# A change to a kernel

A Trainium2 kernel in Tile for eight cores. Each change is traced through the code before it is run; then its result is given, and at the end why.

## The inputs

From the reference program:

~~~python
D_MODEL = 1024
BATCH = 1
SEQ = 1024
DEPTH = 2
GRID_W = 64
CTX_LEN = 256
EPS = 1e-6
ROPE_BASE = 10000.0
Q_BLOCK = 128
MLA_HEADS = 8
MLA_NOPE = 64
MLA_ROPE = 32
MLA_V = 64
Q_LORA = 256
KV_LORA = 128
MLA_WIDTH = MLA_HEADS * MLA_V
LRU_HEADS = 4
LRU_WIDTH = 256
LRU_BLOCK = LRU_WIDTH // LRU_HEADS
CONV_W = 4
LRU_C = 8.0
SGU_GROUPS = 4
SGU_WIDTH = 256
SGU_GROUP_DIM = SGU_WIDTH // SGU_GROUPS
CHUNK = 128
MIX_WIDTH = MLA_WIDTH + LRU_WIDTH + SGU_WIDTH
IN_SIZES = (Q_LORA, KV_LORA, MLA_ROPE, LRU_WIDTH, LRU_WIDTH, SGU_WIDTH, SGU_WIDTH)
IN_WIDTH = sum(IN_SIZES)
IN_SPLITS = tuple(int(s) for s in np.cumsum(IN_SIZES)[:-1])
D_FF_RAW = -(-8 * D_MODEL // 3)
D_FF = (D_FF_RAW + 255) // 256 * 256
kernel_name = 'hybrid_mla_rglru_sgu_dit_block'
F32 = jnp.float32
~~~

The reference program's inputs, by name, type and shape, before any split over the cores:

~~~text
x: bfloat16 [1, 1024, 1024]
c: bfloat16 [1, 1024]
ctx: bfloat16 [1, 256, 1024]
c_ctx: bfloat16 [1024]
norm1: bfloat16 [2, 1024]
norm2: bfloat16 [2, 1024]
w_ada: bfloat16 [2, 1024, 6144]
b_ada: bfloat16 [2, 6144]
w_in: bfloat16 [2, 1024, 1440]
q_a_norm: bfloat16 [2, 256]
w_q_b: bfloat16 [2, 256, 768]
kv_a_norm: bfloat16 [2, 128]
w_kv_b: bfloat16 [2, 128, 1024]
conv_w: bfloat16 [2, 4, 256]
conv_b: bfloat16 [2, 256]
lru_w_r: bfloat16 [2, 2, 4, 64, 64]
lru_b_r: bfloat16 [2, 2, 256]
lru_w_i: bfloat16 [2, 2, 4, 64, 64]
lru_b_i: bfloat16 [2, 2, 256]
lru_lam: bfloat16 [2, 2, 256]
sgu_norm: bfloat16 [2, 256]
sgu_w: bfloat16 [2, 4, 128, 128]
sgu_b: bfloat16 [2, 4, 128]
out_norm: bfloat16 [2, 1024]
w_out: bfloat16 [2, 1024, 1024]
w_ffn_in: bfloat16 [2, 1024, 5632]
w_ffn_out: bfloat16 [2, 2816, 1024]
final_norm: bfloat16 [1024]
~~~

## The kernel

This version passes the check below. Parts that the changes do not touch are left out, as marked.

~~~python
import numpy as np
import concourse.bass as bass
from concourse import mybir
SYNC = mybir.DependencyInfo(mybir.DependencyClass.Sync, mybir.DependencyReason.DATA)
F32 = mybir.dt.float32
BF = mybir.dt.bfloat16
HF = mybir.dt.float16
AF = mybir.ActivationFunctionType
OP = mybir.AluOpType
AX = mybir.AxisListType
CORES = ("core_a", "core_b", "hbm")
EPS = 1e-6
NC_ = 32
NX = 128
T = NC_ + NX
CONVW = 163
# ... lines 17 to 22 left out
def _rope_tables():
    half = 16
    t = np.arange(1024)
    row = (t // 64).astype(np.float32)
    col = (t % 64).astype(np.float32)
    freq = (10000.0 ** (-np.arange(0, half, 2, dtype=np.float32) / half)).astype(np.float32)
# ... lines 29 to 35 stand in the diff
    groups = [list(range(8))]
    pid = nc.partition_id()
    rope_d = nc.inline_tensor(_rope_tables(), name="rope_tab")
    id_d = nc.inline_tensor(np.eye(128, dtype=np.float32), name="ident_tab")
    from contextlib import ExitStack
    es = ExitStack()
    es.enter_context(tc.manual_schedule(engines={mybir.EngineType.Activation}))
    pool = lambda name, bufs=1: es.enter_context(tc.sbuf_pool(name=name, bufs=bufs))
    const = pool("const")
    wts = pool("wts")
    chunks = pool("chunks", 14)
# ... lines 47 to 54 stand in the diff
        if len(bulk_hist) >= 3:
            tc.add_manual_dep(d.ins, bulk_hist[-3].ins.name, SYNC, reason="few loads in flight")
        if after is not None:
            tc.add_manual_dep(d.ins, after.ins.name, SYNC, reason="message first")
        bulk_hist.append(d)
        return d
    vec0 = const.tile([32, 128], BF, name="vec0")
    nc.scalar.dma_start(out=vec0[0:8, :], in_=ins["c"][:, :].rearrange("o (n p) -> (o n) p", p=128))
    nc.sync.dma_start(out=vec0[8:16, :], in_=ins["c_ctx"][:].rearrange("(n p) -> n p", p=128))
    ident_f = const.tile([128, 128], F32, name="ident_f")
    nc.gpsimd.dma_start(out=ident_f[:], in_=id_d[:, :])
    def load_ada(l):
        wa = []
        for q in range(3):
            ch = chunks.tile([128, 8, 256], BF, name="fin_t", tag="fin")
# ... lines 70 to 80 left out
    cch = act.tile([128, 1024], BF, name="cch", tag="asq")
# ... lines 82 to 84 left out
    for name, n in (("kv_a_norm", 1), ("q_a_norm", 2), ("conv_w", 8), ("conv_b", 2), ("lru_b_r", 4), ("lru_b_i", 4),
                    ("lru_lam", 4), ("sgu_norm", 2), ("norm2", 8), ("out_norm", 8)):
        ap = ins[name]
        if len(ap.shape) == 3:
            src = ap[:, :, :].rearrange("l a (n p) -> (l a n) p", p=128)
        else:
            src = ap[:, :].rearrange("l (n p) -> (l n) p", p=128)
# ... lines 92 to 95 left out
    nc.gpsimd.dma_start(out=vecs[r:r + 8, :], in_=ins["final_norm"][:].rearrange("(n p) -> n p", p=128))
    col["final_norm", 0] = r
    col["norm1", 0], col["norm1", 1] = 94 + 16, 94 + 24
    ropet = const.tile([96, 2, T], F32, name="ropet")
    nc.vector.memset(ropet[:], 0.0)
# ... lines 101 to 124 stand in the diff
                for d in range(2):
                    nc.sync.dma_start(
                        out=bd[64 * hf:64 * hf + 64, gi, d, :, 64 * hf:64 * hf + 64],
# ... lines 128 to 140 stand in the diff
            bulk(ch[:], ins["w_out"][l, :, 256 * j:256 * (j + 1)].rearrange("(k p) f -> p k f", p=128))
# ... lines 142 to 147 stand in the diff
            for hlf in range(2):
                ch = chunks.tile([128, 8, 256], BF, name="fin_t", tag="fin")
                bulk(ch[:], ins["w_ffn_in"][l, :, 2816 * hlf + 256 * j:2816 * hlf + 256 * (j + 1)].rearrange("(k p) f -> p k f", p=128))
                pair.append(ch)
            w["fin"].append(pair)
        w["fout"] = []
        for j in range(4):
            parts = []
            for k0, k1 in ((0, 8), (8, 16), (16, 22)):
                fo = chunks.tile([128, k1 - k0, 256], BF, name="fout_t", tag="fin")
                bulk(fo[:], ins["w_ffn_out"][l, 128 * k0:128 * k1, 256 * j:256 * (j + 1)].rearrange("(k p) f -> p k f", p=128))
                parts += [fo[:, k, :] for k in range(k1 - k0)]
            w["fout"].append(parts)
        return w
    ident_b = const.tile([128, 128], BF, name="ident_b")
# ... lines 163 to 168 stand in the diff
    two = const.tile([128, 1], F32, name="two")
    nc.vector.memset(two[:], 2.0)
    mhalf = const.tile([128, 4], F32, name="mhalf")
    nc.vector.memset(mhalf[:], -0.5)
    ones = {}
    for dim in (1024, 512, 256, 128):
        o = const.tile([128, 128], BF, name=f"ones{dim}")
        nc.gpsimd.memset(o[:], 1.0 / dim)
        ones[dim] = o
    cps = ps.tile([128, 32], BF, name="cps", tag="mm")
# ... lines 179 to 184 stand in the diff
    nc.vector.tensor_copy(colv[:, 94:126], cps[:])
    def C(name, l, i=0):
        k = col[name, l] + i
        return colv[:, k:k + 1]
    mods = []
    def modulation(l):
        mine = act.tile([2, 768], HF, name="ada_mine", tag="ada_mine")
# ... lines 192 to 203 left out
        with tc.collective(replica_groups=groups, shared_outs=[every[:]], sems=1) as cc:
            (recv,) = cc.sems
            inc = cc.remote_dma_broadcast_einops(every[:].rearrange("p r a b -> p r (a b)"), msnd[:].rearrange("p a b -> p (a b)"),
                                                 remote_sem=recv, repeat="R p f -> S p R f")
            trig = cc.last_trigger
            cc.wait_inc(recv, inc, acquire=[every[:]])
# ... lines 210 to 264 left out
    def norm_mod(src, n, ni, l, segs, dst, tg, xn=None):
# ... lines 266 to 272 left out
        for hlf in range(2):
            s = slice(4 * hlf, 4 * hlf + 4)
            nc.vector.tensor_tensor(xn[:, s, :], src[:, s, :], rs[:].unsqueeze(1).to_broadcast([128, 4, n]), OP.mult)
            for k in range(4 * hlf, 4 * hlf + 4):
                for c0, c1, w_ in segs:
                    a = ab[:, ni, w_, k:k + 1]
                    b = mod[:, w_, 3 * ni, k:k + 1]
                    if c1 - c0 >= 128:
# ... lines 281 to 290 stand in the diff
    nc.gpsimd.memset(SA[:], 0.0)
    SB = const.tile([128, 4, 17], F32, name="SB")
    nc.gpsimd.memset(SB[:], 0.0)
    SCALE = 1.0 / float(np.sqrt(96.0))
    def layer(l, w):
        last = l == 1
        mod, ab = mods[l]
# ... lines 298 to 326 stand in the diff
            p = (pp or ps).tile([128, T - n0], F32, name="proj_ps", tag=tag)
            wt, off = win[c0]
# ... lines 329 to 400 stand in the diff
            cps_ = ps.tile([128, 8, 128], BF, name="cc_ps", tag="mm")
            for k in range(8):
                nc.tensor.transpose(cps_[:, k, :], cch[:, 128 * k:128 * (k + 1)], ident_b[:])
            nc.vector.tensor_copy(ccT, cps_[:])
# ... lines 405 to 408 left out
        def spatial_in(h_ap):
# ... lines 410 to 417 left out
            nc.vector.tensor_reduce(gs[:], gq[:], AX.X, OP.add)
            nc.vector.tensor_scalar(gs[:], gs[:], 1.0 / 64, EPS, OP.mult, OP.add)
            nc.gpsimd.tensor_tensor(gs[:], gs[:], mhalf[:], OP.pow)
            vg = rot.tile([128, 4, 64], HF, name="vg", tag="vg")
            nc.vector.tensor_tensor(vg[:], gv[:], gs[:].unsqueeze(2).to_broadcast([128, 4, 64]), OP.mult)
            return vg
        vgx = spatial_in(lambda k: hT[:, k, NC_:])
        for t in range(2):
# ... lines 426 to 436 stand in the diff
        for vg, ws, bs, c0, n in parts:
            for t in range(2):
                p = ps.tile([128, n], F32, name="sgu_ps", tag="mm")
                for gg in range(2):
                    g = 2 * t + gg
                    nc.tensor.matmul(p[64 * gg:64 * gg + 64, :], vg[:, g, :], ws[:, g, :], start=True, stop=True)
                tmp = rot.tile([128, 128], F32, name="sgt", tag="sgt")
                nc.vector.scalar_tensor_tensor(tmp[:, 0:n], p[:], C("sgu_norm", l, t), bs[:, t, :], OP.mult, OP.add)
                nc.vector.tensor_tensor(sp[:, t, c0:c0 + n], tmp[:, 0:n], su[:, t, c0:c0 + n], OP.mult)
        yT = act.tile([128, 8, NQ], HF, name="yT", tag="yT")
        def merge2(src, row, name):
            s2 = act.tile([128, 2, NQ], BF, name="m2sq", tag="m2sq" + name)
            nc.vector.tensor_tensor(s2[:], src[:], src[:], OP.mult)
# ... lines 450 to 456 stand in the diff
            nc.vector.tensor_copy(lo, hv[:, bass.ds(pid, 1), t, :, 1:3].rearrange("p o s e -> p (o s) e"))
            nc.vector.tensor_copy(xe[:, t, 34:35], hv[:, bass.ds(pid + 2, 1), t, 0, 0:1].rearrange("p o e -> p (o e)"))
# ... lines 459 to 469 stand in the diff
        tnh = act.tile([128, 4, CONVW], F32, name="tnh", tag="tnh")
        for d in range(2):
            for t in range(2):
                p = ps.tile([128, 2, CONVW], F32, name="gate_ps", tag="mm")
                for gi in range(2):
                    nc.tensor.matmul(p[:, gi, :], w["bd"][:, gi, d, t, :], xc[:, t, :], start=True, stop=True)
# ... lines 476 to 480 left out
        set_a()
        for dt in range(4):
            nc.scalar.activation(aT[:, dt, :], tri[:, 0, dt, :], AF.Exp, bias=sp4n[:, l, dt:dt + 1], scale=sp4n[:, l, dt:dt + 1])
        l2 = act.tile([128, 4, CONVW], F32, name="l2", tag="hl")
        xcf = xc[:].rearrange("p t c -> p (t c)")
        for d in range(2):
            i_ = tri[:, 1, 2 * d:2 * d + 2, :].rearrange("p t c -> p (t c)")
# ... lines 488 to 500 stand in the diff
        for s, (c0, c1) in enumerate(SEG):
            nc.vector.tensor_reduce(lsum[:, s, :], tri[:, 0, :, c0:c1], AX.X, OP.add)
            nc.vector.scalar_tensor_tensor(lsum[:, s, :], lsum[:, s, :], float(c1 - c0), sp4n[:, l, :], OP.add, OP.mult)
        nc.scalar.activation(summ[:, 0, :, :], lsum[:], AF.Exp)
        def scan(dt, s, o, init):
            c0, c1 = SEG[s]
            a_, b_ = aT[:, dt, c0:c1], bT[:, dt, c0:c1]
            if dt >= 2:
                a_, b_, o = a_[:, ::-1], b_[:, ::-1], o[:, ::-1]
# ... lines 510 to 514 left out
        for s, (c0, c1) in enumerate(SEG):
# ... lines 516 to 522 left out
        with tc.collective(replica_groups=groups, shared_outs=[sall[:]], sems=1) as cc:
            (recv,) = cc.sems
            inc = cc.remote_dma_broadcast_einops(sall[:], ssnd[:], remote_sem=recv, repeat="R p f -> S p R f")
            cc.wait_inc(recv, inc, acquire=[sall[:]])
# ... lines 527 to 529 left out
        for ab_, S_ in enumerate((SA, SB)):
            for s in range(2):
                f_ = S_[:, 0:2, 1 + 8 * s:9 + 8 * s]
                nc.vector.tensor_copy(f_, gps[:, :, ab_, s, 0:2].rearrange("p r d -> p d r"))
                b_ = S_[:, 2:4, 1 + 8 * s:9 + 8 * s]
                nc.vector.tensor_copy(b_[:, :, ::-1], gps[:, :, ab_, s, 2:4].rearrange("p r d -> p d r"))
        pre = act.tile([128, 4, 17], F32, name="pre", tag="pre")
        nc.vector.tensor_tensor_scan(pre[:].rearrange("p a b -> p (a b)"), SA[:].rearrange("p a b -> p (a b)"),
                                     SB[:].rearrange("p a b -> p (a b)"), 0.0, OP.mult, OP.add)
        car = act.tile([128, 4, 2], F32, name="car", tag="car")
        pv = pre[:, :, 0:16].rearrange("p d (s r) -> p d s r", r=8)
        nc.vector.tensor_copy(car[:, 0:2, :], pv[:, 0:2, :, bass.ds(pid, 1)].rearrange("p d s o -> p d (s o)"))
        nc.vector.tensor_copy(car[:, 2:4, :], pv[:, 2:4, :, bass.ds(7 - pid, 1)].rearrange("p d s o -> p d (s o)"))
        hh = act.tile([128, 4, NQ], F32, name="hh", tag="tnh")
        for dt in range(4):
# ... lines 545 to 638 stand in the diff
            sq = act.tile([128, 512], F32, name="asq", tag="asq")
            asum = rot.tile([128, 1], F32, name="asum", tag="asum")
            nc.scalar.activation(sq[0:n, :], af, AF.Square, accum_out=asum[0:n, :])
            nc.vector.tensor_scalar(asum[0:n, :], asum[0:n, :], 1.0 / 512, EPS, OP.mult, OP.add)
            nc.gpsimd.tensor_tensor(asum[0:n, :], asum[0:n, :], mhalf[0:n, 0:1], OP.pow)
            an = rot.tile([128, 512], HF, name="an", tag="an")
# ... lines 645 to 658 left out
        if l == 0:
            every1, _ = modulation(1)
# ... lines 661 to 663 left out
        for j in range(22):
            p = ps.tile([128, 2, NQ], F32, name="ff_ps", tag="mm")
            for u in range(2):
                ch = w["fin"][j // 2][u]
                for k in range(8):
                    nc.tensor.matmul(p[:, u, :], ch[:, k, 128 * (j % 2):128 * (j % 2) + 128], h2[:, k, :], start=(k == 0), stop=(k == 7))
            sg = rot.tile([128, NQ], F32, name="sg", tag="sg")
# ... lines 671 to 675 left out
        for m in range(8):
            p = ps.tile([128, NQ], F32, name="fo_ps", tag="mm")
            for j in range(22):
                nc.tensor.matmul(p[:], w["fout"][m // 2][j][:, 128 * (m % 2):128 * (m % 2) + 128], ga[:, j, :], start=(j == 0), stop=(j == 21))
            for c0, c1, w_ in segs:
                nc.vector.scalar_tensor_tensor(xT[:, m, c0:c1], p[:, c0 - Q0:c1 - Q0], mod[:, w_, 5, m:m + 1], xT[:, m, c0:c1], OP.mult, OP.add)
# ... lines 682 to 687 stand in the diff
    xf = xT[:, :, NC_:]
    sq = act.tile([128, 8, 128], BF, name="fsq", tag="sqm")
    nc.scalar.activation(sq[:, 0:4, :], xf[:, 0:4, :], AF.Square)
    nc.vector.tensor_tensor(sq[:, 4:8, :], xf[:, 4:8, :], xf[:, 4:8, :], OP.mult)
    rs = rstd_of(sq, 8, 1024, 128, "f")
    fin = act.tile([128, 8, 128], BF, name="fin_o", tag="xnm")
    for k in range(8):
        nc.vector.scalar_tensor_tensor(fin[:, k, :], xf[:, k, :], C("final_norm", 0, k), rs[:], OP.mult, OP.mult)
    fps = ps.tile([128, 8, 128], BF, name="fps", tag="mm")
    for k in range(8):
# ... lines 698 to 707 stand in the diff
~~~

## The check

Each version is built for the chip and then run in the instruction-level simulator with its race detector on. The run must end, and the outputs must be finite and agree with the reference within bounds. A version can fail by a data race, a semaphore race, a deadlock, NaN or inf, wrong values, a read of memory that it has not written, or a refusal by the build. The simulator fills memory that was never written with NaN and refuses most reads of bytes that still belong to an earlier tile. Tile gives a tile its slot at its first write; tiles of one tag take their slots in the order in which the code first writes them, while other ready work may be reordered; a deadlock over slots is found when the kernel is built.

## Change 1, to the kernel above

~~~diff
--- before.py
+++ after.py
@@ -29,7 +29,8 @@
     ar = row[:, None] * freq
     ac = col[:, None] * freq
     ang = np.concatenate([ar, ar, ac, ac], axis=-1).astype(np.float32)
-    return np.ascontiguousarray(np.stack([np.cos(ang).T, np.sin(ang).T], axis=1)).astype(np.float32)
+    sign = np.tile(np.concatenate([-np.ones(8), np.ones(8)]), 2)
+    return np.ascontiguousarray(np.stack([np.cos(ang).T, (np.sin(ang) * sign).T], axis=1)).astype(np.float32)
 def kernel(tc, ins, outs):
     nc = tc.nc
     out = outs[0]
@@ -47,8 +48,9 @@
     act = pool("act")
     rot = pool("rot", 2)
     rot3 = pool("rot3", 3)
-    ps = es.enter_context(tc.psum_pool(name="ps", bufs=4))
+    ps = es.enter_context(tc.psum_pool(name="ps", bufs=3))
     ps2 = es.enter_context(tc.psum_pool(name="ps2", bufs=2))
+    ps3 = es.enter_context(tc.psum_pool(name="ps3", bufs=1))
     bulk_hist = []
     def bulk(out, in_, after=None):
         d = nc.sync.dma_start(out=out, in_=in_)
@@ -101,24 +103,15 @@
     for p0 in (0, 64):
         nc.gpsimd.dma_start(out=ropet[p0:p0 + 32, :, NC_:], in_=rope_d[:, :, bass.ds(pid * 128, 128)])
         nc.vector.memset(ropet[p0:p0 + 32, 0:1, 0:NC_], 1.0)
-    def load_weights(l, after=None):
-        w = {}
-        w["in"] = {}
-        for n_, (c0, c1) in enumerate(((256, 416), (416, 672), (0, 256), (1184, 1440), (672, 928), (928, 1184))):
-            ch = chunks.tile([128, 8, c1 - c0], BF, name="win_t", tag="fin")
-            bulk(ch[:], ins["w_in"][l, :, c0:c1].rearrange("(k p) f -> p k f", p=128), after if n_ >= 2 else None)
-            for c in range(c0, c1, 32):
-                w["in"][c] = (ch, c - c0)
-            if n_ == 2:
-                w["q"] = wts.tile([128, 2, 768], BF, name="w_q_t", tag="w_q")
-                bulk(w["q"][:], ins["w_q_b"][l, :, :].rearrange("(k p) f -> p k f", p=128))
-                w["kv"] = wts.tile([128, 1024], BF, name="w_kv_t", tag="w_kv")
-                bulk(w["kv"][:], ins["w_kv_b"][l, :, :])
-        if l == 0:
-            bulk(cch[:], ins["ctx"][0, bass.ds((pid // 4) * 128, 128), :])
-        w["sg"] = wts.tile([128, 4, 128], BF, name="w_sg_t", tag="w_sg")
+    def small_weights(l, w):
+        w["q"] = wts.tile([128, 2, 768], BF, name=f"w_q{l}")
+        bulk(w["q"][:], ins["w_q_b"][l, :, :].rearrange("(k p) f -> p k f", p=128))
+        w["kv"] = wts.tile([128, 1024], BF, name=f"w_kv{l}")
+        bulk(w["kv"][:], ins["w_kv_b"][l, :, :])
+    def small_weights2(l, w):
+        w["sg"] = wts.tile([128, 4, 128], BF, name=f"w_sg{l}")
         nc.sync.dma_start(out=w["sg"][:], in_=ins["sgu_w"][l, :, :, :].rearrange("g p q -> p g q"))
-        bd = wts.tile([128, 2, 2, 2, 128], BF, name="bd_t", tag="bd")
+        bd = wts.tile([128, 2, 2, 2, 128], BF, name=f"bd{l}")
         nc.gpsimd.memset(bd[:], 0.0)
         for gi, nm in enumerate(("lru_w_r", "lru_w_i")):
             for hf in range(2):
@@ -128,13 +121,78 @@
                         in_=ins[nm][l, d, :, :, :].rearrange("(t f) i j -> f i t j", f=2)[hf],
                     )
         w["bd"] = bd
-        bsb = wts.tile([128, 2, 128], BF, name="bsb_t", tag="bsb")
+        bsb = wts.tile([128, 2, 128], BF, name=f"bsb{l}")
         for g in range(4):
             nc.sync.dma_start(
                 out=bsb[64 * (g % 2):64 * (g % 2) + 64, g // 2, :],
                 in_=ins["sgu_b"][l, g:g + 1, :].to_broadcast([64, 128]),
             )
         w["bsb"] = bsb
+    def swap_halves(dst, src):
+        for s_ in range(2):
+            nc.gpsimd.tensor_copy(dst[..., s_, :], src[..., 1 - s_, :])
+    def prepare_key(l, w):
+        wch, o = w["in"][384]
+        wkr = wts.tile([128, 8, 2, 96], BF, name=f"wkr{l}", tag="wkr")
+        nc.gpsimd.memset(wkr[:], 0.0)
+        src = wch[:, :, o:o + 32]
+        for p0 in (0, 64):
+            nc.gpsimd.tensor_copy(wkr[:, :, 0, p0:p0 + 32], src)
+            for b_ in range(2):
+                swap_halves(wkr[:, :, 1, p0 + 16 * b_:p0 + 16 * b_ + 16].rearrange("p k (s e) -> p k s e", s=2),
+                            src[:, :, 16 * b_:16 * b_ + 16].rearrange("p k (s e) -> p k s e", s=2))
+        w["kr"] = wkr
+    def prepare(l, w):
+        wqn = wts.tile([128, 2, 512], BF, name=f"wqn{l}")
+        wqr = wts.tile([128, 2, 2, 4, 96], BF, name=f"wqr{l}")
+        nc.gpsimd.memset(wqr[:], 0.0)
+        for k in range(2):
+            full = w["q"][:, k, :].rearrange("p (h c) -> p h c", c=96)
+            nc.gpsimd.tensor_copy(wqn[:, k, :].rearrange("p (h c) -> p h c", c=64), full[:, :, 0:64])
+            pairs = w["q"][:, k, :].rearrange("p (a e c) -> p a e c", e=2, c=96)
+            for e in range(2):
+                src = pairs[:, :, e, 64:96]
+                nc.gpsimd.tensor_copy(wqr[:, 0, k, :, 64 * e:64 * e + 32], src)
+                for b_ in range(2):
+                    c0 = 64 * e + 16 * b_
+                    swap_halves(wqr[:, 1, k, :, c0:c0 + 16].rearrange("p a (s e) -> p a s e", s=2),
+                                src[:, :, 16 * b_:16 * b_ + 16].rearrange("p a (s e) -> p a s e", s=2))
+        w["qn"], w["qr"] = wqn, wqr
+        wk = wts.tile([128, 512], BF, name=f"w_k{l}", tag="w_k")
+        nc.gpsimd.tensor_copy(wk[:].rearrange("p (h c) -> p h c", c=64), w["kv"][:].rearrange("p (h c) -> p h c", c=128)[:, :, 0:64])
+        w["k"] = wk
+        wkT = wts.tile([128, 4, 128], BF, name=f"wkT{l}")
+        p = ps.tile([128, 4, 128], BF, name="wkt_ps", tag="mm")
+        for i_ in range(4):
+            nc.tensor.transpose(p[:, i_, :], wk[:, 128 * i_:128 * i_ + 128], ident_b[:])
+        nc.scalar.copy(wkT[:], p[:])
+        w["kT"] = wkT
+    def prepare2(l, w):
+        wsT = wts.tile([128, 4, 128], BF, name=f"wsT{l}")
+        wps = ps.tile([128, 4, 128], BF, name="wps", tag="mm")
+        for g in range(4):
+            nc.tensor.transpose(wps[:, g, :], w["sg"][:, g, :], ident_b[:])
+        nc.scalar.copy(wsT[:], wps[:])
+        w["sT"] = wsT
+        cwd = wts.tile([128, 4, 2, 128], BF, name=f"cwd{l}")
+        for k in range(4):
+            for t in range(2):
+                nc.gpsimd.tensor_scalar(cwd[:, k, t, :], ident_f[:], C("conv_w", l, 2 * k + t), None, OP.mult)
+        w["cwd"] = cwd
+    w1 = {}
+    def load_weights(l, after=None):
+        w = w1 if l else {}
+        w["in"] = {}
+        for n_, (c0, c1) in enumerate(((256, 416), (416, 672), (0, 256), (1184, 1440), (672, 928), (928, 1184))):
+            ch = chunks.tile([128, 8, c1 - c0], BF, name="win_t", tag="fin")
+            bulk(ch[:], ins["w_in"][l, :, c0:c1].rearrange("(k p) f -> p k f", p=128), after if n_ >= 2 else None)
+            for c in range(c0, c1, 32):
+                w["in"][c] = (ch, c - c0)
+            if n_ == 2 and l == 0:
+                small_weights(l, w)
+        if l == 0:
+            small_weights2(l, w)
+            bulk(cch[:], ins["ctx"][0, bass.ds((pid // 4) * 128, 128), :])
         w["out"] = []
         for j in range(4):
             ch = chunks.tile([128, 8, 256], BF, name="wo_t", tag="fin")
@@ -142,6 +200,8 @@
             w["out"].append(ch)
         if l == 0:
             wada.append(load_ada(1))
+            small_weights(1, w1)
+            small_weights2(1, w1)
         w["fin"] = []
         for j in range(11):
             pair = []
@@ -163,6 +223,8 @@
     nc.vector.tensor_copy(ident_b[:], ident_f[:])
     ident_h = const.tile([128, 128], HF, name="ident_h")
     nc.vector.tensor_copy(ident_h[:], ident_f[:])
+    tiny = const.tile([128, 1], F32, name="tiny")
+    nc.vector.memset(tiny[:], 1e-18)
     epst = const.tile([128, 1], F32, name="epst")
     nc.vector.memset(epst[:], EPS)
     set_a = lambda: nc.scalar.preload_act_table_set("natural_log_exp_and_others")
@@ -179,6 +241,7 @@
     nc.tensor.transpose(cps[:], vec0[:], ident_b[0:32, 0:32])
     csil = const.tile([128, 8, 2], HF, name="csil")
     nc.scalar.activation(csil[:].rearrange("p k w -> p w k"), cps[:, 0:16].rearrange("p (w k) -> p w k", w=2), AF.Silu)
+    set_a()
     one2 = const.tile([1, 2], HF, name="one2")
     nc.vector.memset(one2[:], 1.0)
     colv = const.tile([128, 126], F32, name="colv")
@@ -281,10 +344,11 @@
                         nc.vector.tensor_scalar(dst[:, k, c0:c1], xn[:, k, c0:c1], a, b, OP.mult, OP.add)
                     else:
                         nc.scalar.activation(dst[:, k, c0:c1], xn[:, k, c0:c1], AF.Identity, bias=b, scale=a)
-    KT = const.tile([97, 8, 1280], HF, name="KT", tag="KT")
-    nc.vector.memset(KT[96:97, :, :], 1.0)
     V = const.tile([128, 10, 8, 65], HF, name="V")
     nc.gpsimd.memset(V[:, :, :, 64:65], 1.0)
+    snd = const.tile([128, 2 * T + 12], HF, name="snd")
+    nc.gpsimd.memset(snd[:], 1.0)
+    qR = const.tile([97, 4, T], HF, name="qR")
     halo = const.tile([128, 10, 12], HF, name="halo")
     nc.gpsimd.memset(halo[:], 0.0)
     SA = const.tile([128, 4, 17], F32, name="SA")
@@ -298,29 +362,9 @@
         win = w["in"]
         Q0 = NC_ if last else 0
         NQ = T - Q0
-        wkr = wts.tile([128, 8, 32], BF, name="wkr", tag="wkr")
-        wch, wo_ = win[384]
-        src = wch[:, :, wo_:wo_ + 32].rearrange("p k (b s e) -> p k b s e", b=2, s=2)
-        dst = wkr[:].rearrange("p k (b s e) -> p k b s e", b=2, s=2)
-        for b_ in range(2):
-            nc.gpsimd.tensor_scalar(dst[:, :, b_, 0, :], src[:, :, b_, 1, :], -1.0, None, OP.mult)
-            nc.gpsimd.tensor_copy(dst[:, :, b_, 1, :], src[:, :, b_, 0, :])
-        wqr = wts.tile([128, 2, 8, 32], BF, name="wqr", tag="wqr")
-        for k in range(2):
-            src = w["q"][:, k, :].rearrange("p (h c) -> p h c", c=96)[:, :, 64:96].rearrange("p h (b s e) -> p h b s e", b=2, s=2)
-            dst = wqr[:, k, :, :].rearrange("p h (b s e) -> p h b s e", b=2, s=2)
-            for b_ in range(2):
-                nc.gpsimd.tensor_scalar(dst[:, :, b_, 0, :], src[:, :, b_, 1, :], -1.0, None, OP.mult)
-                nc.gpsimd.tensor_copy(dst[:, :, b_, 1, :], src[:, :, b_, 0, :])
-        w["k"] = wts.tile([128, 512], BF, name="w_k_t", tag="w_k")
-        nc.gpsimd.tensor_copy(w["k"][:].rearrange("p (h c) -> p h c", c=64), w["kv"][:].rearrange("p (h c) -> p h c", c=128)[:, :, 0:64])
-        wsT = wts.tile([128, 4, 128], BF, name="wsT", tag="wsT")
-        wps = ps.tile([128, 4, 128], BF, name="wps", tag="mm")
-        for g in range(4):
-            nc.tensor.transpose(wps[:, g, :], w["sg"][:, g, :], ident_b[:])
-        nc.vector.tensor_copy(wsT[:], wps[:])
         if l:
             set_a()
+            prepare_key(1, w)
         hT = act.tile([128, 8, T], HF, name="hT", tag="hT")
         norm_mod(xT, T, 0, l, ((NC_, T, 0), (0, NC_, 1)), hT, "m")
         def proj(c0, m, n0=0, tag="mm", pp=None, po=0):
@@ -329,72 +373,77 @@
             for k in range(8):
                 nc.tensor.matmul(p[po:po + m, :], wt[:, k, off:off + m], hT[:, k, n0:], start=(k == 0), stop=(k == 7))
             return p
-        snd = act.tile([128, T + 12], HF, name="snd", tag="snd")
-        skr = act.tile([96, T], HF, name="skr", tag="skr")
-        gath = act.tile([128, 8, T + 12], HF, name="gath", tag="gath")
-        gkr = act.tile([96, 8, T], HF, name="gkr", tag="gkr")
+        gath = act.tile([128, 8, 2 * T + 12], HF, name="gath", tag="gath")
         if l == 0:
             late_vectors()
         kvp = proj(256, 128)
-        kva = act.tile([128, T], F32, name="kva", tag="kva")
-        nc.vector.tensor_copy(kva[:], kvp[:])
         sqk = act.tile([128, 1, T], BF, name="sqk", tag="sqk")
         nc.scalar.activation(sqk[:, 0, :], kvp[:], AF.Square)
         krp = ps.tile([96, 2, T], F32, name="krp", tag="mm")
-        for i_, wt in enumerate((wch[:, :, wo_:wo_ + 32], wkr[:])):
+        for i_ in range(2):
             for k in range(8):
-                nc.tensor.matmul(krp[64:96, i_, :], wt[:, k, :], hT[:, k, :], start=(k == 0), stop=(k == 7))
+                nc.tensor.matmul(krp[:, i_, :], w["kr"][:, k, i_, :], hT[:, k, :], start=(k == 0), stop=(k == 7))
         kt1 = act.tile([96, 2, T], F32, name="kt1", tag="kt1")
-        nc.vector.tensor_tensor(kt1[64:96, :, :], krp[64:96, :, :], ropet[64:96, :, :], OP.mult)
-        nc.vector.tensor_tensor(skr[64:96, :], kt1[64:96, 0, :], kt1[64:96, 1, :], OP.add)
+        nc.vector.tensor_tensor(kt1[:], krp[:], ropet[:], OP.mult)
+        for p0 in (0, 64):
+            nc.vector.tensor_tensor(snd[p0:p0 + 32, T:2 * T], kt1[p0:p0 + 32, 0, :], kt1[p0:p0 + 32, 1, :], OP.add)
         rsk = rstd_of(sqk, 1, 128, T, "k")
-        nc.vector.scalar_tensor_tensor(snd[:, 0:T], kva[:], C("kv_a_norm", l), rsk[:], OP.mult, OP.mult)
-        xe = act.tile([128, 2, 166], F32, name="xe", tag="xe")
-        sh = snd[:, T:T + 12].rearrange("p (t s e) -> p t s e", t=2, s=2)
+        nc.vector.scalar_tensor_tensor(snd[:, 0:128], kvp[:, NC_:], C("kv_a_norm", l), rsk[:, NC_:], OP.mult, OP.mult)
+        nc.vector.scalar_tensor_tensor(snd[:, 128:T], kvp[:, 0:NC_], C("kv_a_norm", l), rsk[:, 0:NC_], OP.mult, OP.mult)
+        xe = act.tile([128, 2, 166], HF, name="xe", tag="xe")
+        sh = snd[:, 2 * T:].rearrange("p (t s e) -> p t s e", t=2, s=2)
         for t in range(2):
             xp = proj(416 + 128 * t, 128)
             nc.scalar.copy(xe[:, t, 37:165], xp[:, NC_:])
             nc.scalar.copy(xe[:, t, 2:34], xp[:, 0:NC_])
-            for s, (c0, c1) in enumerate(((0, NC_), (NC_, T))):
-                nc.vector.tensor_copy(sh[:, t, s, 0:1], xp[:, c0:c0 + 1])
-                nc.vector.tensor_copy(sh[:, t, s, 1:3], xp[:, c1 - 2:c1])
-        with tc.collective(replica_groups=groups, shared_outs=[gath[:], gkr[:]], sems=1) as cc:
+        for s, (c0, c1) in enumerate(((2, 34), (37, 165))):
+            nc.vector.tensor_copy(sh[:, :, s, 0:1], xe[:, :, c0:c0 + 1])
+            nc.vector.tensor_copy(sh[:, :, s, 1:3], xe[:, :, c1 - 2:c1])
+        with tc.collective(replica_groups=groups, shared_outs=[gath[:]], sems=1) as cc:
             (recv,) = cc.sems
-            inc = cc.remote_dma_broadcast_einops(gkr[64:96, :, :], skr[64:96, :], remote_sem=recv, repeat="R p f -> S p R f")
-            inc += cc.remote_dma_broadcast_einops(gath[:], snd[:], remote_sem=recv, repeat="R p f -> S p R f")
-            cc.wait_inc(recv, inc, acquire=[gath[:], gkr[:]])
-        qa = act.tile([128, 2, T], F32, name="qa", tag="qa")
+            inc = cc.remote_dma_broadcast_einops(gath[:], snd[:], remote_sem=recv, repeat="R p f -> S p R f")
+            cc.wait_inc(recv, inc, acquire=[gath[:]])
         sqq = act.tile([128, 2, T], BF, name="sqq", tag="sqq")
+        qps = []
         for t in range(2):
             qp = proj(128 * t, 128)
-            nc.vector.tensor_copy(qa[:, t, :], qp[:])
             nc.scalar.activation(sqq[:, t, :], qp[:], AF.Square)
+            qps.append(qp)
         rsq = rstd_of(sqq, 2, 256, T, "q")
         qan = act.tile([128, 2, T], HF, name="qan", tag="qan")
         for t in range(2):
-            nc.vector.scalar_tensor_tensor(qan[:, t, :], qa[:, t, :], C("q_a_norm", l, t), rsq[:], OP.mult, OP.mult)
-        qT = act.tile([97, 8, T], HF, name="qT", tag="qT")
+            nc.vector.scalar_tensor_tensor(qan[:, t, :], qps[t][:], C("q_a_norm", l, t), rsq[:], OP.mult, OP.mult)
+        qn = act.tile([128, 4, T], HF, name="qn", tag="qn")
+        for a0, na in ((0, 2), (2, 2)):
+            p = ps.tile([128, na, T], F32, name="qn_ps", tag="mm")
+            for a in range(na):
+                for k in range(2):
+                    nc.tensor.matmul(p[:, a, :], w["qn"][:, k, 128 * (a0 + a):128 * (a0 + a) + 128], qan[:, k, :], start=(k == 0), stop=(k == 1))
+            nc.scalar.copy(qn[:, a0:a0 + na, :], p[:])
+        qL = act.tile([128, 8, T], HF, name="qL", tag="qL")
         for h0, nh in ((0, 3), (3, 3), (6, 2)):
-            qp = ps.tile([96, nh, T], F32, name="qps", tag="mm")
-            rp = ps.tile([96, nh, T], F32, name="rps", tag="mm")
+            p = ps.tile([128, nh, T], F32, name="ql_ps", tag="mm")
             for hh in range(nh):
                 h = h0 + hh
-                for k in range(2):
-                    nc.tensor.matmul(qp[:, hh, :], w["q"][:, k, 96 * h:96 * h + 96], qan[:, k, :], start=(k == 0), stop=(k == 1))
-            for hh in range(nh):
-                h = h0 + hh
-                for k in range(2):
-                    nc.tensor.matmul(rp[64:96, hh, :], wqr[:, k, h, :], qan[:, k, :], start=(k == 0), stop=(k == 1))
-            nc.scalar.copy(qT[0:64, h0:h0 + nh, :], qp[0:64, :, :])
-            t1 = rot.tile([96, 3, T], F32, name="qt1", tag="qt1", bufs=1)
-            t2 = rot.tile([96, 3, T], F32, name="qt2", tag="qt2", bufs=1)
-            cosb = ropet[64:96, 0:1, :].to_broadcast([32, nh, T])
-            sinb = ropet[64:96, 1:2, :].to_broadcast([32, nh, T])
-            nc.vector.tensor_tensor(t1[64:96, 0:nh, :], qp[64:96, :, :], cosb, OP.mult)
-            nc.vector.tensor_tensor(t2[64:96, 0:nh, :], rp[64:96, :, :], sinb, OP.mult)
-            nc.vector.tensor_tensor(qT[64:96, h0:h0 + nh, :], t1[64:96, 0:nh, :], t2[64:96, 0:nh, :], OP.add)
+                b0 = 64 * (h % 2)
+                nc.tensor.matmul(p[:, hh, :], w["kT"][b0:b0 + 64, h // 2, :], qn[b0:b0 + 64, h // 2, :], start=True, stop=True)
+            nc.scalar.copy(qL[:, h0:h0 + nh, :], p[:])
+        for a0 in (0, 2):
+            qt = [rot.tile([96, 2, T], F32, name="qt", tag=f"qt{i_}", bufs=1) for i_ in range(2)]
+            for i_ in range(2):
+                p = ps.tile([96, 2, T], F32, name="qr_ps", tag="mm")
+                for a in range(2):
+                    for k in range(2):
+                        nc.tensor.matmul(p[:, a, :], w["qr"][:, i_, k, a0 + a, :], qan[:, k, :], start=(k == 0), stop=(k == 1))
+                tab = ropet[:, i_:i_ + 1, :].to_broadcast([96, 2, T])
+                nc.vector.tensor_tensor(qt[i_][:], p[:], tab, OP.mult)
+            for p0 in (0, 64):
+                nc.vector.tensor_tensor(qR[p0:p0 + 32, a0:a0 + 2, :], qt[0][p0:p0 + 32, :, :], qt[1][p0:p0 + 32, :, :], OP.add)
         if l == 0:
             lru_constants()
+            prepare2(l, w)
+            prepare(1, w1)
+            prepare2(1, w1)
         if not last:
             cc3 = act.tile([128, 3, 8, 128], HF, name="cc3", tag="ga")
             ccT = cc3[:, 0, :, :]
@@ -426,11 +475,11 @@
             nc.scalar.activation(gr[:, t, :], proj(672 + 128 * t, 128, Q0)[:], AF.Gelu_apprx_tanh)
             nc.scalar.activation(su[:, t, :], proj(928 + 128 * t, 128, Q0)[:], AF.Gelu_apprx_tanh)
         sp = act.tile([128, 2, NQ], F32, name="sp", tag="sp")
-        parts = [(vgx, wsT[:], w["bsb"][:], NC_ - Q0, 128)]
+        parts = [(vgx, w["sT"][:], w["bsb"][:], NC_ - Q0, 128)]
         if not last:
             vgc = spatial_in(lambda k: hcc[:, k, :])
             wsc = act.tile([128, 4, 32], BF, name="wsc", tag="wsc")
-            nc.vector.tensor_copy(wsc[:], wsT[:, :, bass.ds((pid % 4) * 32, 32)])
+            nc.vector.tensor_copy(wsc[:], w["sT"][:, :, bass.ds((pid % 4) * 32, 32)])
             bsc = act.tile([128, 2, 32], BF, name="bsc", tag="bsc")
             nc.vector.tensor_copy(bsc[:], w["bsb"][:, :, bass.ds((pid % 4) * 32, 32)])
             parts.append((vgc, wsc[:], bsc[:], 0, 32))
@@ -450,7 +499,108 @@
             rs = rstd_of(s2, 2, 256, NQ, name)
             for t in range(2):
                 nc.vector.scalar_tensor_tensor(yT[:, row + t, :], src[:, t, :], C("out_norm", l, row + t), rs[:], OP.mult, OP.mult)
-        nc.vector.tensor_copy(halo[:, 1:9, :], gath[:, :, T:T + 12])
+        lctx = act.tile([128, 2, 8, NC_], HF, name="lctx", tag="lctx")
+        nc.vector.tensor_copy(lctx[:], gath[:, :, 128:192].rearrange("p r (a c) -> p a r c", a=2))
+        lcf = lctx[:].rearrange("p a r c -> p a (r c)")
+        def lat(k):
+            return lcf[:, 0, 128 * k:128 * k + 128] if k < 2 else gath[:, k - 2, 0:128]
+        def krope(k, p0, n):
+            return lcf[p0:p0 + n, 1, 128 * k:128 * k + 128] if k < 2 else gath[p0:p0 + n, k - 2, 192:320]
+        kvv = w["kv"][:].rearrange("p (h c) -> p h c", c=128)
+        for kt in range(10):
+            p = ps.tile([128, 512], F32, name="vp", tag="mm")
+            nc.tensor.matmul(p[:], lat(kt), kvv[:, :, 64:128], start=True, stop=True)
+            nc.scalar.copy(V[:, kt, :, 0:64], p[:].rearrange("p (h c) -> p h c", c=64))
+        merge2(sp, 6, "s")
+        att = act.tile([128, 8, 64], F32, name="att", tag="att")
+        den = act.tile([128, 8], F32, name="den", tag="den")
+        def finish(o, n, q, at_, dn_):
+            nc.vector.reciprocal(dn_[0:n, 4 * q:4 * q + 4], o[0:n, :, 64:65].rearrange("p h o -> p (h o)"))
+            nc.vector.tensor_tensor(at_[0:n, 4 * q:4 * q + 4, :], o[0:n, :, 0:64],
+                                    dn_[0:n, 4 * q:4 * q + 4].unsqueeze(2).to_broadcast([n, 4, 64]), OP.mult)
+        mxp = act.tile([128, 8, 3], F32, name="mxp", tag="mxp")
+        mx = act.tile([128, 8], HF, name="mx", tag="mx")
+        def maxima(g):
+            for a in (2 * g, 2 * g + 1):
+                for ci in range(3):
+                    n = 256 if ci == 0 else 512
+                    p = ps2.tile([128, 2, 512], F32, name="sc", tag="big")
+                    for e in range(2):
+                        src = lcf[:, 0, :] if ci == 0 else gath[:, 4 * ci - 4:4 * ci, 0:128]
+                        nc.tensor.matmul(p[:, e, 0:n], qL[:, 2 * a + e, NC_:], src, start=True, stop=False)
+                    for e in range(2):
+                        p0 = 64 * e
+                        src = lcf[p0:p0 + 32, 1, :] if ci == 0 else gath[p0:p0 + 32, 4 * ci - 4:4 * ci, 192:320]
+                        nc.tensor.matmul(p[:, e, 0:n], qR[p0:p0 + 32, a, NC_:], src, start=False, stop=True)
+                    nc.vector.tensor_reduce(mxp[:, 2 * a:2 * a + 2, ci], p[:, :, 0:n], AX.X, OP.max)
+            nc.vector.tensor_reduce(mx[:, 4 * g:4 * g + 4], mxp[:, 4 * g:4 * g + 4, :], AX.X, OP.max)
+        def max_rows(g):
+            mrow = ps.tile([97, 2, 128], F32, name="mrow", tag="mm")
+            for a in range(2):
+                for e in range(2):
+                    p0 = 32 + 64 * e
+                    h = 4 * g + 2 * a + e
+                    nc.tensor.matmul(mrow[p0:p0 + 1, a, :], mx[:, h:h + 1], ident_h[:], start=True, stop=True)
+            for p0 in (32, 96):
+                nc.scalar.activation(qR[p0:p0 + 1, 2 * g:2 * g + 2, NC_:], mrow[p0:p0 + 1, :, :], AF.Copy, scale=-1.0)
+        def weighted(g):
+            o = ps3.tile([128, 4, 65], F32, name="pv_ps", tag="pv")
+            for a in (2 * g, 2 * g + 1):
+                pt = rot.tile([128, 2, 10, 128], BF, name="pt", tag="pt")
+                for k0, kn in ((0, 4), (4, 4), (8, 2)):
+                    p = ps2.tile([128, 2, 4, 128], F32, name="st", tag="big")
+                    for kk in range(kn):
+                        for e in range(2):
+                            nc.tensor.matmul(p[:, e, kk, :], lat(k0 + kk), qL[:, 2 * a + e, NC_:], start=(kk == 0), stop=False, skip_group_check=True)
+                    for kk in range(kn):
+                        for e in range(2):
+                            p0 = 64 * e
+                            nc.tensor.matmul(p[:, e, kk, :], krope(k0 + kk, p0, 33), qR[p0:p0 + 33, a, NC_:], start=False, stop=(kk == kn - 1), skip_group_check=True)
+                    nc.scalar.activation(pt[:, :, k0:k0 + kn, :], p[:, :, 0:kn, :], AF.Exp, scale=SCALE)
+                for e in range(2):
+                    h = 2 * a + e
+                    for k in range(10):
+                        nc.tensor.matmul(o[:, h - 4 * g, :], pt[:, e, k, :], V[:, k, h, :], start=(k == 0), stop=(k == 9))
+            finish(o, 128, g, att, den)
+        attc = act.tile([32, 8, 64], F32, name="attc", tag="attc")
+        def context_queries():
+            mxc = act.tile([128, 2], HF, name="mxc", tag="mxc")
+            for i_ in range(2):
+                p = ps.tile([128, 256], F32, name="scc", tag="mm")
+                for j in range(4):
+                    nc.tensor.matmul(p[32 * j:32 * j + 32, :], qL[:, 4 * i_ + j, 0:NC_], lcf[:, 0, :], start=True, stop=False, skip_group_check=True)
+                for j in range(4):
+                    p0 = 64 * (j % 2)
+                    nc.tensor.matmul(p[32 * j:32 * j + 32, :], qR[p0:p0 + 32, 2 * i_ + j // 2, 0:NC_], lcf[p0:p0 + 32, 1, :], start=False, stop=True, skip_group_check=True, tile_position=(p0, 32 * j))
+                nc.vector.tensor_reduce(mxc[:, i_:i_ + 1], p[:], AX.X, OP.max)
+            mcr = ps.tile([97, 4, 32], F32, name="mcr", tag="mm")
+            for h in range(8):
+                j = h % 4
+                p0 = 32 + 64 * (h % 2)
+                nc.tensor.matmul(mcr[p0:p0 + 1, h // 2, :], mxc[:, h // 4:h // 4 + 1], ident_h[:, 32 * j:32 * j + 32], start=True, stop=True)
+            for p0 in (32, 96):
+                nc.scalar.activation(qR[p0:p0 + 1, :, 0:NC_], mcr[p0:p0 + 1, :, :], AF.Copy, scale=-1.0)
+            denc = act.tile([32, 8], F32, name="denc", tag="denc")
+            ptc = act.tile([128, 2, 4, 2, 32], BF, name="ptc", tag="ptc")
+            p = ps2.tile([128, 2, 512], F32, name="stc", tag="big")
+            pq = p[:, :, 0:256].rearrange("p e (a k q) -> p e a k q", a=4, k=2)
+            for a in range(4):
+                for k in range(2):
+                    for e in range(2):
+                        nc.tensor.matmul(pq[:, e, a, k, :], lat(k), qL[:, 2 * a + e, 0:NC_], start=(a == 0 and k == 0), stop=False, skip_group_check=True)
+            for a in range(4):
+                for k in range(2):
+                    for e in range(2):
+                        nc.tensor.matmul(pq[:, e, a, k, :], krope(k, 64 * e, 33), qR[64 * e:64 * e + 33, a, 0:NC_], start=False, stop=(a == 3 and k == 1), skip_group_check=True)
+            nc.scalar.activation(ptc[:].rearrange("p e a k q -> p e (a k q)"), p[:, :, 0:256], AF.Exp, scale=SCALE)
+            for g in range(2):
+                o = ps.tile([32, 4, 65], F32, name="pvc", tag="mm")
+                for hh_ in range(4):
+                    h = 4 * g + hh_
+                    for k in range(2):
+                        nc.tensor.matmul(o[:, hh_, :], ptc[:, h % 2, h // 2, k, :], V[:, k, h, :], start=(k == 0), stop=(k == 1))
+                finish(o, 32, g, attc, denc)
+        nc.vector.tensor_copy(halo[:, 1:9, :], gath[:, :, 2 * T:])
         hv = halo[:].rearrange("p r (t s e) -> p r t s e", t=2, s=2)
         for t in range(2):
             lo = xe[:, t, 0:70].rearrange("p (s e) -> p s e", e=35)[:, :, 0:2]
@@ -459,11 +609,10 @@
             nc.vector.tensor_copy(xe[:, t, 165:166], hv[:, bass.ds(pid + 2, 1), t, 1, 0:1].rearrange("p o e -> p (o e)"))
         xc = act.tile([128, 2, CONVW], HF, name="xc", tag="xc")
         for t in range(2):
-            acc = rot.tile([128, CONVW], F32, name="cacc", tag="cacc")
-            nc.vector.tensor_scalar(acc[:], xe[:, t, 0:CONVW], C("conv_w", l, t), C("conv_b", l, t), OP.mult, OP.add)
-            for k in range(1, 4):
-                o = xc[:, t, :] if k == 3 else acc[:]
-                nc.vector.scalar_tensor_tensor(o, xe[:, t, k:k + CONVW], C("conv_w", l, 2 * k + t), acc[:], OP.mult, OP.add)
+            p = ps.tile([128, CONVW], F32, name="conv_ps", tag="mm")
+            for k in range(4):
+                nc.tensor.matmul(p[:], w["cwd"][:, k, t, :], xe[:, t, k:k + CONVW], start=(k == 0), stop=(k == 3))
+            nc.scalar.activation(xc[:, t, :], p[:], AF.Identity, bias=C("conv_b", l, t))
         tri = act.tile([128, 2, 4, CONVW], F32, name="tri", tag="tri")
         aT = act.tile([128, 4, CONVW], F32, name="aT", tag="aT")
         bT = act.tile([128, 4, CONVW], F32, name="bT", tag="bT")
@@ -488,13 +637,13 @@
             b_ = bT[:, 2 * d:2 * d + 2, :].rearrange("p t c -> p (t c)")
             n_ = tnh[:, 2 * d:2 * d + 2, :].rearrange("p t c -> p (t c)")
             nc.vector.scalar_tensor_tensor(b_, i_, 1.0, xcf, OP.add, OP.mult)
-            nc.vector.tensor_scalar(n_, n_, 1e-18, None, OP.max)
             m_ = l2[:, 2 * d:2 * d + 2, :].rearrange("p t c -> p (t c)")
             nc.scalar.activation(m_, n_, AF.Ln, bias=two[:, 0:1], scale=2.0)
-            nc.scalar.activation(n_, n_, AF.Ln)
+            nc.scalar.activation(n_, n_, AF.Ln, bias=tiny[:, 0:1])
             nc.vector.tensor_tensor(n_, n_, m_, OP.subtract)
             nc.scalar.activation(n_, n_, AF.Exp, scale=0.5)
             nc.vector.tensor_tensor(b_, b_, n_, OP.mult)
+        maxima(0)
         SEG = ((0, NC_), (35, CONVW))
         summ = act.tile([128, 2, 2, 4], F32, name="summ", tag="summ")
         lsum = act.tile([128, 2, 4], F32, name="lsum", tag="lsum")
@@ -545,94 +694,19 @@
             if not last:
                 scan(dt, 0, hh[:, dt, 0:NC_], car[:, dt, 0:1])
             scan(dt, 1, hh[:, dt, NC_ - Q0:], car[:, dt, 1:2])
+        max_rows(0)
+        if not last:
+            context_queries()
+        weighted(0)
+        maxima(1)
+        max_rows(1)
         rec = act.tile([128, 2, NQ], F32, name="rec", tag="hl")
         nc.vector.tensor_tensor(rec[:], hh[:, 0:2, :], hh[:, 2:4, :], OP.add)
         nc.vector.tensor_tensor(rec[:], rec[:], gr[:], OP.mult)
+        weighted(1)
         merge2(rec, 4, "r")
-        for h in range(8):
-            eng = nc.gpsimd if h % 2 else nc.vector
-            eng.tensor_copy(KT[64:96, h, 0:256].rearrange("p (r c) -> p r c", c=32), gkr[64:96, :, 0:NC_])
-            eng.tensor_copy(KT[64:96, h, 256:1280].rearrange("p (r c) -> p r c", c=128), gkr[64:96, :, NC_:T])
-        kvv = w["kv"][:].rearrange("p (h c) -> p h c", c=128)
-        lctx = act.tile([128, 8, NC_], HF, name="lctx", tag="lctx")
-        nc.gpsimd.tensor_copy(lctx[:], gath[:, :, 0:NC_])
-        lcf = lctx[:].rearrange("p r c -> p (r c)")
-        for i_ in range(4):
-            for c0, n, src in ((0, 256, lcf), (256, 512, gath[:, 0:4, NC_:T]), (768, 512, gath[:, 4:8, NC_:T])):
-                p = ps.tile([128, n], F32, name="kp", tag="mm")
-                nc.tensor.matmul(p[:], w["k"][:, 128 * i_:128 * i_ + 128], src, start=True, stop=True)
-                nc.scalar.copy(KT[0:64, 2 * i_, c0:c0 + n], p[0:64, :])
-                nc.vector.tensor_copy(KT[0:64, 2 * i_ + 1, c0:c0 + n], p[64:128, :])
-        for kt in range(10):
-            src = lcf[:, 128 * kt:128 * kt + 128] if kt < 2 else gath[:, kt - 2, NC_:T]
-            p = ps.tile([128, 512], F32, name="vp", tag="mm")
-            nc.tensor.matmul(p[:], src, kvv[:, :, 64:128], start=True, stop=True)
-            eng = nc.scalar.copy if kt % 2 else nc.vector.tensor_copy
-            eng(V[:, kt, :, 0:64], p[:].rearrange("p (h c) -> p h c", c=64))
-        merge2(sp, 6, "s")
-        mxp = act.tile([128, 8, 3], F32, name="mxp", tag="mxp")
-        mx = act.tile([128, 8], HF, name="mx", tag="mx")
-        for h in range(8):
-            for ci, (c0, n) in enumerate(((0, 512), (512, 512), (1024, 256))):
-                p = ps.tile([128, n], F32, name="sc", tag="mm")
-                nc.tensor.matmul(p[:], qT[0:96, h, NC_:T], KT[0:96, h, c0:c0 + n], start=True, stop=True)
-                nc.vector.tensor_reduce(mxp[:, h, ci:ci + 1], p[:], AX.X, OP.max)
-        nc.vector.tensor_reduce(mx[:], mxp[:], AX.X, OP.max)
-        for hq in range(2):
-            mrow = ps.tile([97, 4, 128], F32, name="mrow", tag="mm")
-            for hh_ in range(4):
-                h = 4 * hq + hh_
-                nc.tensor.matmul(mrow[96:97, hh_, :], mx[:, h:h + 1], ident_h[:], start=True, stop=True)
-            nc.vector.tensor_scalar(qT[96:97, 4 * hq:4 * hq + 4, NC_:T], mrow[96:97, :, :], -1.0, None, OP.mult)
-        if not last:
-            mxc = act.tile([128, 2], HF, name="mxc", tag="mxc")
-            for i_ in range(2):
-                p = ps.tile([128, 256], F32, name="scc", tag="mm")
-                for j in range(4):
-                    nc.tensor.matmul(p[32 * j:32 * j + 32, :], qT[0:96, 4 * i_ + j, 0:NC_], KT[0:96, 4 * i_ + j, 0:256], start=True, stop=True)
-                nc.vector.tensor_reduce(mxc[:, i_:i_ + 1], p[:], AX.X, OP.max)
-            mcr = ps.tile([97, 8, 32], F32, name="mcr", tag="mm")
-            for h in range(8):
-                j = h % 4
-                nc.tensor.matmul(mcr[96:97, h, :], mxc[:, h // 4:h // 4 + 1], ident_h[:, 32 * j:32 * j + 32], start=True, stop=True)
-            nc.vector.tensor_scalar(qT[96:97, :, 0:NC_], mcr[96:97, :, :], -1.0, None, OP.mult)
-        att = act.tile([128, 8, 64], F32, name="att", tag="att")
-        den = act.tile([128, 8], F32, name="den", tag="den")
-        def finish(o, n, q, at_, dn_):
-            nc.vector.reciprocal(dn_[0:n, 4 * q:4 * q + 4], o[0:n, :, 64:65].rearrange("p h o -> p (h o)"))
-            nc.vector.tensor_tensor(at_[0:n, 4 * q:4 * q + 4, :], o[0:n, :, 0:64],
-                                    dn_[0:n, 4 * q:4 * q + 4].unsqueeze(2).to_broadcast([n, 4, 64]), OP.mult)
-        for hq in range(2):
-            o = ps2.tile([128, 4, 65], F32, name="pv_ps", tag="pv")
-            for hh_ in range(4):
-                h = 4 * hq + hh_
-                pt = rot.tile([128, 10, 128], BF, name="pt", tag="pt")
-                for k0, kn in ((0, 4), (4, 4), (8, 2)):
-                    p = ps2.tile([128, 4, 128], F32, name="st", tag="st")
-                    for kk in range(kn):
-                        k = k0 + kk
-                        nc.tensor.matmul(p[:, kk, :], KT[:, h, 128 * k:128 * k + 128], qT[:, h, NC_:T], start=True, stop=True)
-                    nc.scalar.activation(pt[:, k0:k0 + kn, :], p[:, 0:kn, :], AF.Exp, scale=SCALE)
-                for k in range(10):
-                    nc.tensor.matmul(o[:, hh_, :], pt[:, k, :], V[:, k, h, :], start=(k == 0), stop=(k == 9))
-            finish(o, 128, hq, att, den)
         todo = [(att, 128, NC_ - Q0)]
         if not last:
-            attc = act.tile([32, 8, 64], F32, name="attc", tag="attc")
-            denc = act.tile([32, 8], F32, name="denc", tag="denc")
-            ptc = act.tile([128, 8, 2, 32], BF, name="ptc", tag="ptc")
-            p = ps2.tile([128, 8, 2, 32], F32, name="stc", tag="st")
-            for h in range(8):
-                for k in range(2):
-                    nc.tensor.matmul(p[:, h, k, :], KT[:, h, 128 * k:128 * k + 128], qT[:, h, 0:NC_], start=True, stop=True)
-            nc.scalar.activation(ptc[:], p[:], AF.Exp, scale=SCALE)
-            for hq in range(2):
-                o = ps2.tile([32, 4, 65], F32, name="pvc", tag="pv")
-                for hh_ in range(4):
-                    h = 4 * hq + hh_
-                    for k in range(2):
-                        nc.tensor.matmul(o[:, hh_, :], ptc[:, h, k, :], V[:, k, h, :], start=(k == 0), stop=(k == 1))
-                finish(o, 32, hq, attc, denc)
             todo.append((attc, 32, 0))
         for at_, n, c0 in todo:
             af = at_[:].rearrange("p h c -> p (h c)")
@@ -682,6 +756,8 @@
     every0, trig0 = modulation(0)
     w0 = load_weights(0, trig0)
     modulation_end(0, every0)
+    prepare_key(0, w0)
+    prepare(0, w0)
     layer(0, w0)
     layer(1, load_weights(1))
     set_a()
@@ -698,10 +774,13 @@
         nc.tensor.transpose(fps[:, k, :], fin[:, k, :], ident_b[:])
     omine = act.tile([128, 1024], BF, name="omine", tag="att")
     nc.vector.tensor_copy(omine[:], fps[:].rearrange("p k c -> p (k c)"))
-    oall = const.tile([128, 8, 1024], BF, name="oall", tag="KT")
-    with tc.collective(replica_groups=groups, shared_outs=[oall[:]], sems=1) as cc:
-        (recv,) = cc.sems
-        inc = cc.remote_dma_broadcast_einops(oall[:], omine[:], remote_sem=recv, repeat="R p f -> S p R f")
-        cc.wait_inc(recv, inc, acquire=[oall[:]])
-    nc.sync.dma_start(out=out[0, :, :].rearrange("(r p) f -> p r f", r=8), in_=oall[:])
+    oalls = [chunks.tile([128, 8, 256], BF, name="oall", tag="fin") for _ in range(4)]
+    with tc.collective(replica_groups=groups, shared_outs=[o[:] for o in oalls], sems=4) as cc:
+        incs = []
+        for j in range(4):
+            incs.append(cc.remote_dma_broadcast_einops(oalls[j][:], omine[:, 256 * j:256 * (j + 1)], remote_sem=cc.sems[j], repeat="R p f -> S p R f"))
+        for j in range(4):
+            cc.wait_inc(cc.sems[j], incs[j], acquire=[oalls[j][:]])
+    for j in range(4):
+        nc.sync.dma_start(out=out[0, :, 256 * j:256 * (j + 1)].rearrange("(r p) f -> p r f", r=8), in_=oalls[j][:])
     es.close()
~~~

### Trace

1. Inventory, in diff order.
 - `_rope_tables`: sine multiplied by a ±1 sign.
 - Pools: `ps` goes from 4 to 3 buffers, and `ps3` is new with one.
 - Weights: per-layer tiles `w_q{l}`, `wqn{l}`, `wqr{l}`, `wkT{l}`, `wsT{l}`, `cwd{l}`; `wkr` and `w_k` keep shared tags; layer 1's small weights load into `w1` early.
 - New constants `tiny`, `snd` (ones) and `qR`; `KT` is removed.
 - Layer: one gather of width 332; queries are absorbed into latent space (`qn`, `qL`), rope goes to `qR`.
 - Attention: `maxima`, `max_rows`, `weighted`, `context_queries`, with tag "big" of two banks per tile.
 - Convolution moves to TensorE; the clamp becomes a bias.
 - Output: four `oall` tiles, four semaphores.

2. Rope sign. Formerly the first half of each 16 held `-src[1]`. Now `swap_halves` copies `src[..., 1 - s_, :]` unsigned, and `sign` is eight -1 then eight +1, tiled twice to 32. Columns 0–7 get -sin·src[8..15], as before.

3. Gather layout, T=160. `snd[:, 0:128]` is image latent, 128:160 context latent, 160:192 context rope, 192:320 image rope, 320:332 halo. `lctx` takes 128:192 as (a=2, c=32), so a=0 is latent and a=1 rope. `krope` for k≥2 reads 192:320. Is row 32 of `krope(k, 0, 33)` ever written? `nc.gpsimd.memset(snd[:], 1.0)` writes it, and the rope adds touch only rows 0:32 and 64:96. Rows 32 and 96 therefore stay 1 and meet the -max rows of `qR`.

4. Max rows. `max_rows(g)` puts head 4g+2a+e on partition 32+64e, column block a; the copy goes to `qR[..., 2g+a]`. `weighted` reads pair a'=2g+a and rows 64e..64e+32. For head 7: g=1, a=1, e=1, partition 96, pair 3. The context form agrees: head 7 is i_=1, j=3, pair 3. `maxima(g)` and `max_rows(g)` are written before the matching `weighted(g)`; each 33-row read therefore depends on the activation writing that row.

5. PSUM totals. `ps` 3 banks, "big" 2×4096 bytes = 4 banks, "pv" 1 bank: 8. Largest "mm" tile is `cc_ps`, 2048 bytes. Whether an unprinted helper also takes a `ps2` tag cannot be read here. With three "mm" slots, `qps` holds two and `rstd_of(sqq...)` can have the third; `kvp`, `krp` and the k reduction likewise need at most three.

6. Weights in time. "fin" has 14 slots: 3 for the first modulation, 6 input, 4 output make 13; the three for `load_ada(1)` need two freed by `modulation(0)`. The loads into `w1` follow without waiting for layer 0. `w1["q"]` exists in Python when `prepare(1, w1)` is reached. `wkr` for layer 1 is rewritten after layer 0's last reader, under tag dependencies. `ones{dim}` shows that names give separate tags in a one-buffer pool.

7. SBUF. `wts` goes from 12288 to 39936 bytes; `KT` returns 20480; `pt` adds 5120. Net growth is about 10 KB, and the total cannot be formed from the printed lines.

8. Accumulation bits in `weighted`. p is [128, 2, 4, 128] fp32: e steps 2048 bytes, so each e has its own bank. kk=0 with `start` clears the bank's bits, kk=1..3 overwrite clear columns, then rope matmuls add. This follows the Trainium skill's PSUM page: one `first_mm` per bank, disjoint columns. Are the rope matmuls, on row tiles 0 and 64, in one bank? No: e=0 goes to the first bank, e=1 to the second. `maxima` and `stc` split e the same way.

9. Do other matmuls use two row tiles? `scc`: j=0 uses rows 0 and quadrant 0, j=1 rows 64 and quadrant 1, in one bank. The measured collision in the Trainium skill's PSUM page is per bank × quadrant, so this spot is doubtful by the vendor's bank-level wording but clean by the measured one.

10. `ql_ps`: `p = ps.tile([128, nh, T], F32, ...)`, 3·160·4 = 1920 bytes, one bank. The matmul is `nc.tensor.matmul(p[:, hh, :], w["kT"][b0:b0 + 64, h // 2, :], qn[b0:b0 + 64, h // 2, :], ...)` with `b0 = 64 * (h % 2)`.
 First group: h=0 contracts rows 0–63 into columns 0:160; h=1 contracts rows 64–127 into 160:320; h=2 rows 0–63 into 320:480. Middle group: h=3,4,5 use rows 64, 0, 64. Last: h=6,7 use rows 0, 64. Each writes all 128 partitions, so every quadrant of the bank is shared by two row tiles.

11. Does anything order h=0 against h=1? Both depend only on `wkT` and the `qn` copies; no semaphore or other engine stands between them. Queue order on TensorE gives issue order, and matmuls on distinct row groups run concurrently, starting a few ns apart, according to the Trainium skill's TensorE page. Its PSUM page records that TensorE writes from different row tiles of one tiling mode into one bank × quadrant raise the collision, with 160 columns well above the 4 named there. Tile serializes pairs on two engines; two TensorE writes get queue order only, which does not cover row tiles. Disjoint columns do not help. The question stays open in the code: no line closes it, and it is a PSUM bank conflict.

12. Convolution: `xe` has 166 columns, k=3 reads 3:166; 0:2, 34:37 and 165 come from the halo copies, 2:34 and 37:165 from ScalarE. `cwd` BF16 with fp16 moving is the mix already used by `proj`. `tiny` is memset to 1e-18 before use; the sign of `tnh` is set in lines left out.

13. Output: `oall` is [128, 8, 256], 4096 bytes, matching a "fin" slot; `omine` slices 256j..256j+256; each tile has its own semaphore and increment count, and every output DMA reads a tile acquired in the collective.

14. Weighing. Layout, head indices, slots and accumulation bits agree. The `ql_ps` loop puts two row tiles into one bank back to back, on every core and both layers, early in layer 0, before the `scc` doubt. The forecast is a PSUM bank conflict there; what could let it pass is a detector that treats matmuls of one queue as ordered.

Verdict before the run: it fails with a data race (chance of passing: 36 in 100).

### Result

The version failed with a data race.

~~~text
concourse.bass_interp.WorkerRaceCondition: Worker process crashed during simulation: 1 (exit code 1), 2 (exit code 1), 3 (exit code 1), 4 (exit code 1), 5 (exit code 1), 6 (exit code 1), 7 (exit code 1), 8 (exit code 1)
Worker 1 raised bass_rust.PsumBankConflict: PSUM bank conflict (core 0): PE WRITE(ql_ps_627) and the earlier PE WRITE(ql_ps_627) both use PSUM bank 0, partitions 0-31, and nothing orders them: the earlier instruction is PE instruction #262 and engine PE is only synchronized with PE instructions through #254. PSUM collision: two Tensor Engine matmuls from different row tiles (stationary operands at SBUF partitions 0 and 64, tiling mode 64x128) write the same PSUM bank quadrant (partitions 0-127 and 0-127) without ordering. The PE array runs different row tiles of one tiling mode concurrently; o [cut]
Prior Instruction I-628 :  PE Matmult wait:S[Activation_88]>=25 out=[dt.float32@ql_ps_627_set:[[480, 128], [1, 160]]] in=[dt.float16@qn_613_set:[[640, 64], [1, 160]], dt.bfloat16@wkT0_465_set:[[512, 64], [1, 128]]] start_tensor_calc=True stop_tensor_calc=True tile_size=(64, 128) tile_position=(0, 0) ldweights=False  layer=timed_kernel
Current Instruction I-629 :  PE Matmult out=[dt.float32@ql_ps_627_set+160:[[480, 128], [1, 160]]] in=[dt.float16@qn_613_set+40960:[[640, 64], [1, 160]], dt.bfloat16@wkT0_465_set+32768:[[512, 64], [1, 128]]] start_tensor_calc=True stop_tensor_calc=True tile_size=(64, 128) tile_position=(64, 0) ldweights=False  layer=timed_kernel
Prior Instruction Traceback:
File "kernel.py", line 761, in kernel
layer(0, w0)
File "kernel.py", line 429, in layer
nc.tensor.matmul(p[:, hh, :], w["kT"][b0:b0 + 64, h // 2, :], qn[b0:b0 + 64, h // 2, :], start=True, stop=True)
~~~

## Trying a fix

Steps 10 and 11 found it: `ql_ps_627`, bank 0, I-628 (head 0, tile position (0, 0)) against I-629 (head 1, (64, 0), offset 160), mode 64x128. A repair must give each row tile its own bank; two-bank "big" tiles do so.

~~~diff
--- before.py
+++ after.py
@@ -422,11 +422,13 @@
             nc.scalar.copy(qn[:, a0:a0 + na, :], p[:])
         qL = act.tile([128, 8, T], HF, name="qL", tag="qL")
-        for h0, nh in ((0, 3), (3, 3), (6, 2)):
-            p = ps.tile([128, nh, T], F32, name="ql_ps", tag="mm")
-            for hh in range(nh):
-                h = h0 + hh
-                b0 = 64 * (h % 2)
-                nc.tensor.matmul(p[:, hh, :], w["kT"][b0:b0 + 64, h // 2, :], qn[b0:b0 + 64, h // 2, :], start=True, stop=True)
-            nc.scalar.copy(qL[:, h0:h0 + nh, :], p[:])
+        for a0 in (0, 2):
+            p = ps2.tile([128, 2, 512], F32, name="ql_ps", tag="big")
+            for a in range(2):
+                for e in range(2):
+                    b0 = 64 * e
+                    nc.tensor.matmul(p[:, e, T * a:T * a + T], w["kT"][b0:b0 + 64, a0 + a, :], qn[b0:b0 + 64, a0 + a, :], start=True, stop=True)
+            qd = qL[:, 2 * a0:2 * a0 + 4, :].rearrange("p (a e) t -> p a e t", e=2)
+            for e in range(2):
+                nc.scalar.copy(qd[:, :, e, :], p[:, e, 0:2 * T].rearrange("p (a t) -> p a t", t=T))
         for a0 in (0, 2):
             qt = [rot.tile([96, 2, T], F32, name="qt", tag=f"qt{i_}", bufs=1) for i_ in range(2)]
~~~

Even heads now write only the first bank and odd heads only the second, 320 of 512 columns each, and "big" keeps its 4096 bytes per tile, so PSUM stays at 8 banks. The two copies fill heads 2a+e as before. `scc` still mixes row tiles in one bank, but in different quadrants. The rest of the large change has not yet run past this point, so wrong values or a later race remain possible. Chance of passing: 71 in 100.

The patched version passed the check.

The run confirms that `ql_ps` split by `e` passes, and with it the rest of change 1; the patched version was not run on a chip. The patch cures the fault and undoes nothing. `ql_ps` moves from the "mm" slots to the "big" slots, which it now shares with the score tiles. "A repair must give each row tile its own bank" is too strong: an ordering between the two writes would also serve.

## Why change 1 failed

The deciding rule is the one in step 11, from the message and the Trainium skill's PSUM page: TensorE writes from different row tiles of one tiling mode into one bank and quadrant need an order that queue order does not give. Before the change the printed matmuls had stationary operands that all started at SBUF partition 0, so no such pair arose. The hazard is real on a chip: that page measured error 1004 from four fp32 columns up.

The trace in hindsight. The trace's forecast was right, and for the right cause; steps 10 and 11 decided it.

Step 14's reservation, a detector that treats one queue as ordered, is settled: it does not between row tiles of one tiling mode. Step 9's `scc` doubt is settled for the check: the patched version keeps those lines as change 1 wrote them, and passed. For a chip it is not. The vendor's bank-level wording forbids different row tiles in one bank at once, while the measured collision is per bank and quadrant.

Step 7 lacked a total, and step 12 left the sign of `tnh` to lines left out; the patched version was built and its outputs agreed with the reference, so neither stopped it.

To carry over. When matmuls run on different row tiles, as when a contraction sits on SBUF rows 0–63 for one and 64–127 for the next, check for each such pair whether both write one PSUM bank and quadrant. If both do so in one tiling mode and nothing beyond queue order orders them, order them or, for example, give each row tile its own bank; separate columns are not enough.
